# A change to a kernel

A Trainium2 kernel in Tile for eight cores. Each change is traced through the code before it is run; then its result is given, and at the end why.

## The inputs

From the reference program:

~~~python
D_MODEL = 1024
BATCH = 1
SEQ = 1024
DEPTH = 1
GRID_W = 64
CTX_LEN = 256
EPS = 1e-6
RG_WIDTH = D_MODEL
RG_BLOCKS = 16
RG_BLOCK = RG_WIDTH // RG_BLOCKS
RG_C = 8.0
CONV_W = 4
CONV_PAD_LEFT = 2
ML_WIDTH = D_MODEL
ML_HEADS = 4
ML_HEAD_DIM = ML_WIDTH // ML_HEADS
ML_QKV_BLOCK = 4
ML_CHUNK = 64
N_IN = 2 * RG_WIDTH + 2 * ML_WIDTH + 2 * D_MODEL
D_FF = int(math.ceil(8 * D_MODEL / 3 / 256)) * 256
kernel_name = "hybrid_rglru_mlstm_dit_block"
~~~

The reference program's inputs, by name, type and shape, before any split over the cores:

~~~text
x: bfloat16 [1, 1024, 1024]
c: bfloat16 [1, 1024]
ctx: bfloat16 [1, 256, 1024]
c_ctx: bfloat16 [1024]
w_mod: bfloat16 [1, 1024, 6144]
b_mod: bfloat16 [1, 6144]
norm1_g: bfloat16 [1, 1024]
norm2_g: bfloat16 [1, 1024]
w_in: bfloat16 [1, 1024, 6144]
rg_conv_w: bfloat16 [1, 4, 1024]
rg_conv_b: bfloat16 [1, 1024]
rg_wa: bfloat16 [1, 2, 16, 64, 64]
rg_ba: bfloat16 [1, 2, 1024]
rg_wx: bfloat16 [1, 2, 16, 64, 64]
rg_bx: bfloat16 [1, 2, 1024]
rg_lambda: bfloat16 [1, 2, 1024]
ml_conv_w: bfloat16 [1, 4, 1024]
ml_conv_b: bfloat16 [1, 1024]
ml_wq: bfloat16 [1, 256, 4, 4]
ml_wk: bfloat16 [1, 256, 4, 4]
ml_wv: bfloat16 [1, 256, 4, 4]
ml_wi: bfloat16 [1, 2, 3072, 4]
ml_bi: bfloat16 [1, 2, 4]
ml_wf: bfloat16 [1, 2, 3072, 4]
ml_bf: bfloat16 [1, 2, 4]
ml_norm_g: bfloat16 [1, 1024]
ml_skip: bfloat16 [1, 1024]
w_branch_rg: bfloat16 [1, 1024, 1024]
w_branch_ml: bfloat16 [1, 1024, 1024]
w_out: bfloat16 [1, 1024, 1024]
w_ffn_in: bfloat16 [1, 1024, 5632]
w_ffn_out: bfloat16 [1, 2816, 1024]
final_norm_g: bfloat16 [1024]
~~~

## The kernel

This version passes the check below. Parts that the changes do not touch are left out, as marked.

~~~python
from contextlib import ExitStack
import ml_dtypes
import numpy as np
import concourse.bass as bass
import concourse.tile as tile
from concourse import mybir
BF = mybir.dt.bfloat16
F32 = mybir.dt.float32
FR = mybir.dt.float32r
AF = mybir.ActivationFunctionType
ALU = mybir.AluOpType
AX = mybir.AxisListType
ET = mybir.EngineType
ALL = ("core_a", "core_b", "hbm")
PAIR = ("core_a", "core_b")
GROUP = [list(range(8))]
EPS = 1e-6
NEG = -1.0e30
NJ = 11
D_FF = 2816
def input_shard_spec():
    return {
        "w_mod": (None, None, ALL),
        "b_mod": (None, ALL),
        "rg_conv_w": (None, None, ALL),
        "rg_conv_b": (None, ALL),
        "rg_wa": (None, None, ALL, None, None),
        "rg_wx": (None, None, ALL, None, None),
        "rg_ba": (None, None, ALL),
        "rg_bx": (None, None, ALL),
        "rg_lambda": (None, None, ALL),
        "ml_bi": (None, "hbm", PAIR),
        "ml_bf": (None, "hbm", PAIR),
        "ml_norm_g": (None, ALL),
        "ml_skip": (None, ALL),
    }
def _consts():
# ... lines 38 to 41 left out
    for d in range(2):
        ok = (i[:, None] <= i[None, :]) if d == 0 else (i[:, None] >= i[None, :])
        f32[d, :, 0:128] = ok
        f32[d, 127 if d == 0 else 0, 128:256] = 1.0
        p = np.array([0, 1] + [2 + n for n in range(8)]) if d == 0 else np.array([1, 0] + [9 - n for n in range(8)])
        before = p[:, None] < p[None, :]
# ... lines 48 to 50 left out
        b16[d, :, 0:512] = np.tile(mst.T, (1, 4))
        b16[d, :, 512:1024] = np.tile(mst, (1, 4))
# ... lines 53 to 58 left out
def kernel(tc, ins, outs):
    nc = tc.nc
    V, S, P, T, Y = nc.vector, nc.scalar, nc.gpsimd, nc.tensor, nc.sync
    pid = nc.partition_id()
# ... lines 63 to 70 left out
    with es:
        ps = es.enter_context(tc.psum_pool(name="ps", bufs=8))
        K = es.enter_context(tc.sbuf_pool(name="keep", bufs=1))
        A = es.enter_context(tc.sbuf_pool(name="arena", bufs=1))
        def bank(dt=F32, shape=None):
            return ps.tile(shape or [128, 512], dt, name="bank", tag="bank")
        def at(kb, shape, dt, name, bufs=None):
            return A.tile(shape, dt, name=name, offset=int(kb * 1024), bufs=bufs)
        def exchange(dst, src, stream, **pat):
            with tc.collective(replica_groups=GROUP, shared_outs=[dst], sems=1, stream=stream) as cc:
                (r,) = cc.sems
                inc = cc.remote_dma_broadcast_einops(dst, src, remote_sem=r, **pat)
                cc.wait_inc(r, inc, acquire=[dst])
        hp = pid // 2
        x_t = at(12, [128, 1024], BF, "x_t")
        Y.dma_start(out=x_t[:], in_=ins["x"][0].rearrange("(r c) e -> c r e", c=64)[bass.ds(pid * 8, 8), :, :])
        cx_t = at(14, [32, 1024], BF, "cx_t")
        Y.dma_start(out=cx_t[:], in_=ins["ctx"][0, bass.ds(pid * 32, 32), :])
        cst = K.tile([128, 288], BF, name="cst")
        S.dma_start(out=cst[:], in_=t_cs[:, :])
        identb, onesb, bmask = cst[:, 0:128], cst[:, 128:256], cst[:, 256:288]
        va = K.tile([128, 128], BF, name="va")
        V.memset(va[:], 0.0)
        S.dma_start(out=va[0:8, :], in_=ins["c"][0].rearrange("(k p) -> k p", p=128))
        S.dma_start(out=va[8:16, :], in_=ins["c_ctx"][:].rearrange("(k p) -> k p", p=128))
        Y.dma_start(out=va[16:22, :], in_=ins["b_mod"][0].rearrange("(k p) -> k p", p=128))
        Y.dma_start(out=va[22:30, :], in_=ins["norm1_g"][0].rearrange("(k p) -> k p", p=128))
        wm = at(0, [128, 8, 768], BF, "wm")
        wmv = ins["w_mod"][0].rearrange("(k p) n -> p k n", p=128)
        for q in range(2):
            Y.dma_start(out=wm[:, 4 * q : 4 * q + 4], in_=wmv[:, 4 * q : 4 * q + 4])
        S.dma_start(out=va[30:38, :], in_=ins["norm2_g"][0].rearrange("(k p) -> k p", p=128))
        S.dma_start(out=va[38:46, :], in_=ins["final_norm_g"][:].rearrange("(k p) -> k p", p=128))
        identf = K.tile([128, 128], F32, name="identf")
        S.dma_start(out=identf[:], in_=t_ci[:, :])
        win = ins["w_in"][0].rearrange("(k p) n -> p k n", p=128)
        w1 = at(18, [128, 8, 256], BF, "w1")
        Y.dma_start(out=w1[:], in_=win[:, :, bass.ds(hp * 256 + 2048, 256)])
        w1r = at(22, [128, 8, 128], BF, "w1r")
        Y.dma_start(out=w1r[:], in_=win[:, :, bass.ds(pid * 128, 128)])
        vb = K.tile([128, 128], BF, name="vb")
        V.memset(vb[:], 0.0)
        for b in range(2):
            Y.dma_start(out=vb[4 + 4 * b : 8 + 4 * b, :], in_=ins["ml_conv_w"][0, :, bass.ds(hp * 256 + b * 128, 128)])
        Y.dma_start(out=vb[13:15, :], in_=ins["ml_conv_b"][0, bass.ds(hp * 256, 256)].rearrange("(b n) -> b n", b=2))
        Y.dma_start(out=vb[0:4, :], in_=ins["rg_conv_w"][0])
        Y.dma_start(out=vb[12:13, :], in_=ins["rg_conv_b"][:, :])
        Y.dma_start(out=vb[15:17, :], in_=ins["rg_ba"][0])
        Y.dma_start(out=vb[17:19, :], in_=ins["rg_bx"][0])
        Y.dma_start(out=vb[19:21, :], in_=ins["rg_lambda"][0])
        Y.dma_start(out=vb[21:22, :], in_=ins["ml_norm_g"][:, :])
        Y.dma_start(out=vb[22:23, :], in_=ins["ml_skip"][:, :])
        w4 = K.tile([128, 3, 2, 4], BF, name="w4")
        for q, nm in enumerate(("ml_wq", "ml_wk", "ml_wv")):
            for b in range(2):
                Y.dma_start(out=w4[:, q, b, :], in_=ins[nm][0, bass.ds(hp * 64 + b * 32, 32)].rearrange("n i o -> (n i) o"))
        wgt = K.tile([128, 2, 3, 2, 2, 4], BF, name="wgt")
        for g, nm in enumerate(("ml_wi", "ml_wf")):
            for q in range(3):
                for b in range(2):
                    Y.dma_start(
                        out=wgt[:, g, q, b, :, :],
                        in_=ins[nm][0, :, bass.ds(hp * 256 + b * 128 + q * 1024, 128), :].rearrange("d c h -> c d h"),
                    )
        gbias = K.tile([128, 2], BF, name="gbias")
        Y.dma_start(out=gbias[:, 0:1], in_=ins["ml_bi"][0, 0, :].partition_broadcast(128))
        Y.dma_start(out=gbias[:, 1:2], in_=ins["ml_bf"][0, 0, :].partition_broadcast(128))
        rgw = at(41, [128, 2, 2, 128], BF, "rgw")
        V.memset(rgw[:], 0.0)
        for g, nm in enumerate(("rg_wa", "rg_wx")):
            for b in range(2):
                Y.dma_start(
                    out=rgw[b * 64 : b * 64 + 64, :, g, b * 64 : b * 64 + 64],
                    in_=ins[nm][0, :, b].rearrange("d i o -> i d o"),
                )
        w2 = at(108, [128, 8, 4, 128], BF, "w2")
        for b, base in enumerate((1024, 3072, 4096, 5120)):
            Y.dma_start(out=w2[:, :, b, :], in_=win[:, :, bass.ds(pid * 128 + base, 128)])
        dcf = at(44, [128, 366], F32, "dcf")
        Y.dma_start(out=dcf[:], in_=t_cf[bass.ds(d * 128, 128), :])
        dcb = at(46, [128, 1024], BF, "dcb")
        Y.dma_start(out=dcb[:], in_=t_cb[bass.ds(d * 128, 128), :])
        epsf = K.tile([128, 1], F32, name="epsf")
        V.memset(epsf[:], EPS)
        onesf = K.tile([128, 128], F32, name="onesf")
        V.memset(onesf[:], 1.0)
        mine = K.tile([128, 8, 160], BF, name="mine")
        gat = at(88, [128, 2, 8, 4, 160], BF, "gat")
        for h in range(2):
            pt = bank(BF, [128, 4, 160])
            for k in range(4):
                kk = 4 * h + k
                T.transpose(pt[:, k, 0:128], x_t[:, kk * 128 : kk * 128 + 128], identb)
                T.transpose(pt[:, k, 128:160], cx_t[:, kk * 128 : kk * 128 + 128], identb[0:32, 0:32])
            V.tensor_copy(mine[:, 4 * h : 4 * h + 4, :], pt[:])
            exchange(
                gat[:, h].rearrange("p r k t -> p r (k t)"),
                mine[:, 4 * h : 4 * h + 4, :].rearrange("p k t -> p (k t)"),
                f"x{h}",
                repeat="R p f -> S p R f",
            )
        xT = mine[:, :, 0:128]
        pv = bank(BF, [128, 128])
        T.transpose(pv[:], va[:], identb)
        vA = K.tile([128, 128], F32, name="vA")
        V.tensor_copy(vA[:], pv[:])
        sil = K.tile([128, 8, 2], BF, name="sil")
        S.activation(sil[:].rearrange("p k c -> p c k"), vA[:, 0:16].rearrange("p (c k) -> p c k", c=2), AF.Silu)
        ss = K.tile([128, 2], F32, name="ss")
        V.memset(ss[:], 1.0)
        junk = at(26, [128, 1024], BF, "junk")
        S.activation(junk[:], x_t[:], AF.Square, accum_out=ss[:, 0:1])
        junk2 = at(28, [32, 1024], BF, "junk2")
        V.scalar_tensor_tensor(junk2[:], cx_t[:], 1.0, cx_t[:], op0=ALU.mult, op1=ALU.mult, accum_out=ss[0:32, 1:2])
        mmine = K.tile([128, 14], F32, name="mmine")
        rs = mmine[:, 12:14]
        S.activation(rs, ss[:], AF.Sqrt, scale=1.0 / 1024, bias=epsf[:])
        V.reciprocal(rs, rs)
        pm = bank()
        for j in range(6):
            for k in range(8):
                T.matmul(pm[:, 2 * j : 2 * j + 2], wm[:, k, j * 128 : (j + 1) * 128], sil[:, k, :], start=(k == 0), stop=(k == 7))
        V.tensor_tensor(
            mmine[:, 0:12].rearrange("p (j c) -> p j c", c=2),
            pm[:, 0:12].rearrange("p (j c) -> p j c", c=2),
            vA[:, 16:22].unsqueeze(2).to_broadcast([128, 6, 2]),
            op=ALU.add,
        )
        mall = K.tile([128, 8, 14], F32, name="mall")
        exchange(mall[:], mmine[:], "mods", repeat="R p f -> S p R f")
        pvb = bank(BF, [128, 128])
        T.transpose(pvb[:], vb[:], identb)
        vB = K.tile([128, 128], F32, name="vB")
        V.tensor_copy(vB[:], pvb[:])
        kap = K.tile([128, 2], F32, name="kap")
        S.activation(kap[:], vB[:, 19:21], AF.Exp, scale=-1.0)
        S.activation(kap[:], kap[:], AF.Ln, bias=1.0)
        nkap = K.tile([128, 2], F32, name="nkap")
        V.tensor_scalar(nkap[:], kap[:], -4.0, None, op0=ALU.mult)
        V.tensor_scalar(kap[:], kap[:], 4.0, None, op0=ALU.mult)
        hb = K.tile([128, 4], F32, name="hb")
        V.tensor_scalar(hb[:], vB[:, 15:19], 0.5, None, op0=ALU.mult)
        ngh = K.tile([128, 2], F32, name="ngh")
        V.tensor_scalar(ngh[:], vB[:, 21:23], 0.5, None, op0=ALU.mult)
        gbf = K.tile([128, 2], F32, name="gbf")
        V.tensor_copy(gbf[:], gbias[:])
        cdr = at(36, [128, 4, 128], BF, "cdr")
        cdm = at(32, [128, 2, 4, 128], FR, "cdm")
        for b in range(2):
            for j in range(4):
# ... lines 221 to 235 left out
        for q in range(3):
            for b in range(2):
                T.transpose(pbt[:, 2 * q + b, :], bd[q][b], identb)
        bdt = at(38.5, [128, 6, 128], BF, "bdt")
        V.tensor_copy(bdt[:], pbt[:])
        pqk = bank()
        for b in range(2):
            T.matmul(pqk[:, b * 128 : (b + 1) * 128], bdt[:, b, :], bdt[:, 2 + b, :], start=True, stop=True)
        mqk = at(40, [128, 2, 128], FR, "mqk")
        V.tensor_scalar(mqk[:], pqk[:, 0:256].rearrange("p (b n) -> p b n", b=2), 1.0 / 16, None, op0=ALU.mult)
        bdv = at(43, [128, 2, 128], FR, "bdv")
        for b in range(2):
            V.tensor_copy(bdv[:, b, :], bd[2][b])
        wgo = K.tile([128, 3, 2, 4, 2, 2], BF, name="wgo")
        for g in range(2):
            for b in range(2):
                for q in range(3):
                    V.tensor_scalar(
                        wgo[:, q, b, :, :, g],
                        wgt[:, g, q, b].rearrange("p d h -> p h d"),
                        1.0 / 32 if q == 1 else 0.5,
                        None,
                        op0=ALU.mult,
# ... lines 259 to 261 left out
        for b in range(2):
            T.matmul(pg[:, 32 * b : 32 * b + 16], bdt[:, b, :], wgf[:, 0, b, :], start=True, stop=False)
            T.matmul(pg[:, 32 * b : 32 * b + 16], bdt[:, 2 + b, :], wgf[:, 1, b, :], start=False, stop=True)
            T.matmul(pg[:, 32 * b + 16 : 32 * b + 32], bdt[:, 4 + b, :], wgf[:, 2, b, :], start=True, stop=True)
        gxu = K.tile([128, 64], FR, name="gxu")
        V.tensor_copy(gxu[:], pg[:, 0:64])
        gat32 = at(48, [128, 8, 1280], FR, "gat32")
        for k in range(8):
            (V.tensor_copy if k % 2 else S.copy)(gat32[:, k, 0:1024].rearrange("p (r t) -> p r t", r=8), gat[:, k // 4, :, k % 4, 0:128])
            (V.tensor_copy if k % 2 else S.copy)(gat32[:, k, 1024:1280].rearrange("p (r t) -> p r t", r=8), gat[:, k // 4, :, k % 4, 128:160])
        mvt = K.tile([128, 8, 12], F32, name="mvt")
        V.tensor_copy(mvt[:], mall[:, :, 0:12])
        mv = mvt[:].rearrange("p r (i c) -> p (r i) c", c=2)
        g1n, g2n, gfn = vA[:, 22:30], vA[:, 30:38], vA[:, 38:46]
        s1 = K.tile([128, 8, 2], F32, name="s1")
        for c in range(2):
            V.scalar_tensor_tensor(s1[:, :, c], mv[:, 8:16, c], 1.0, g1n, op0=ALU.add, op1=ALU.mult)
        shb = K.tile([128, 8, 2], BF, name="shb")
        V.tensor_copy(shb[:], mv[:, 0:8, :])
        wl = at(116, [128, 8, 256], FR, "wl")
        wc = at(124, [128, 8, 256], FR, "wc")
        wlr = at(132, [128, 8, 128], BF, "wlr")
        wcr = at(134, [128, 8, 128], BF, "wcr")
        for k in range(8):
            V.tensor_scalar(wl[:, k], w1[:, k], s1[:, k, 0:1], None, op0=ALU.mult)
            S.activation(wc[:, k], w1[:, k], AF.Copy, scale=s1[:, k, 1:2])
        for k in range(8):
            P.tensor_scalar(wlr[:, k], w1r[:, k], s1[:, k, 0:1], None, op0=ALU.mult)
            P.tensor_scalar(wcr[:, k], w1r[:, k], s1[:, k, 1:2], None, op0=ALU.mult)
        s2 = K.tile([128, 8], F32, name="s2")
        V.scalar_tensor_tensor(s2[:], mv[:, 32:40, 0], 1.0, g2n, op0=ALU.add, op1=ALU.mult)
        gate1h = K.tile([128, 8], F32, name="gate1h")
        V.tensor_scalar(gate1h[:], mv[:, 16:24, 0], 0.5, None, op0=ALU.mult)
        sh2, gate2 = mv[:, 24:32, 0], mv[:, 40:48, 0]
        rsb = at(183.5, [128, 1280], F32, "rsb")
        ub = at(136, [128, 2, 1288], FR, "ub")
        rb = at(188.5, [128, 1288], BF, "rb")
        z8 = K.tile([128, 8], F32, name="z8")
        P.memset(z8[:], 0.0)
        for t in (ub[:, 0], ub[:, 1], rb[:]):
            P.tensor_copy(t[:, 0:2], z8[:, 0:2])
            P.tensor_copy(t[:, 1026:1029], z8[:, 0:3])
            P.tensor_copy(t[:, 1285:1288], z8[:, 0:3])
        def evac(o, hh):
            n = 256 if hh == 2 else 512
            t = at(191.25, [128, 512], F32, "ev", bufs=2)
            V.tensor_tensor(t[:, 0:n], o[:, 0:n], rsb[:, 512 * hh : 512 * hh + n], op=ALU.mult)
            return t[:, 0:n]
        def proj(b, hh):
            n = 256 if hh == 2 else 512
            o = bank()
            for k in range(8):
                if b < 2:
                    T.matmul(o[:, 0:n], (wc if hh == 2 else wl)[:, k, b * 128 : b * 128 + 128], gat32[:, k, 512 * hh : 512 * hh + n], start=(k == 0), stop=(k == 7))
                else:
                    rhs = gat[:, k // 4, :, k % 4, 128:160] if hh == 2 else gat[:, k // 4, 4 * hh : 4 * hh + 4, k % 4, 0:128]
                    T.matmul(o[:, 0:n], (wcr if hh == 2 else wlr)[:, k, :], rhs, start=(k == 0), stop=(k == 7))
            return o
        def proj_out(o, b, hh):
            t = evac(o, hh)
            bi = bias[:, b, (1 if hh == 2 else 0) : (2 if hh == 2 else 1)]
            if hh == 2:
                dst = ub[:, b, 1029:1285] if b < 2 else rb[:, 1029:1285]
                S.activation(dst, t, AF.Identity, bias=bi)
            elif b < 2:
                S.activation(ub[:, b, 2 + 512 * hh : 2 + 512 * hh + 512], t, AF.Identity, bias=bi)
            else:
                dst = rb[:, 2:1026].rearrange("p (r c) -> p c r", c=64)[:, 32 * hh : 32 * hh + 32, :]
                S.activation(dst, t.rearrange("p (c r) -> p c r", r=16), AF.Identity, bias=bi)
        for h in range(2):
            o = bank()
            for r_ in range(4):
                T.matmul(o[:, r_ * 128 : (r_ + 1) * 128], mall[:, 4 * h + r_, 12:13].to_broadcast([128, 128]), identf[:], start=True, stop=True)
            V.tensor_copy(rsb[:, 512 * h : 512 * h + 512], o[:])
        o = bank()
        for r_ in range(8):
            T.matmul(o[:, r_ * 32 : (r_ + 1) * 32], mall[0:32, r_, 13:14].to_broadcast([32, 128]), identf[0:32, 0:32], start=True, stop=True)
        V.tensor_copy(rsb[:, 1024:1280], o[:, 0:256])
        pb = bank()
        for b in range(3):
            for k in range(8):
                wsrc = w1[:, k, b * 128 : b * 128 + 128] if b < 2 else w1r[:, k, :]
                T.matmul(pb[:, 2 * b : 2 * b + 2], wsrc, shb[:, k, :], start=(k == 0), stop=(k == 7))
        bias = K.tile([128, 3, 2], F32, name="bias")
        V.tensor_copy(bias[:], pb[:, 0:6].rearrange("p (j c) -> p j c", c=2))
        def mat(kb, nm, name):
            t = at(kb, [128, 8, 1024], BF, name)
            for h in range(4):
                Y.dma_start(out=t[:, 2 * h : 2 * h + 2], in_=ins[nm][0].rearrange("(k p) n -> p k n", p=128)[:, 2 * h : 2 * h + 2])
            return t
        fsrc = ins["w_ffn_in"][0].rearrange("(k p) n -> p k n", p=128)
        fofs = [88, 96, 104, 48, 56, 64, 72, 80, 120, 128, 0]
        wfi = {}
        def ffn_in(j):
            t = at(fofs[j], [128, 8, 2, 256], BF, f"wfi{j}")
            for g in range(2):
                Y.dma_start(out=t[:, :, g, :], in_=fsrc[:, :, g * D_FF + 256 * j : g * D_FF + 256 * j + 256])
            wfi[j] = t
        gofs = [8, 16, 24, 32, 40, 112]
        wfo = {}
        def ffn_out(j):
            n = 4 if j < 5 else 2
            t = at(gofs[j], [128, n, 1024], BF, f"wfo{j}")
            for a in range(0, n, 2):
                r0 = 512 * j + 128 * a
                Y.dma_start(out=t[:, a : a + 2, :], in_=ins["w_ffn_out"][0, r0 : r0 + 256, :].rearrange("(a p) n -> p a n", p=128))
            wfo[j] = t
        wbr = mat(0, "w_branch_rg", "wbr")
        wbm = mat(16, "w_branch_ml", "wbm")
        for b in range(2):
            for hh in (0, 1, 2):
                proj_out(proj(b, hh), b, hh)
        def conv(buf, i, seg):
            o = bank()
            base, n = (1027, 256) if seg == 2 else (512 * seg, 512)
            for j in range(4):
                T.matmul(o[:, 0:n], cdr[:, j, :] if i == 0 else cdm[:, i - 1, j, :], buf[:, base + j : base + j + n], start=(j == 0), stop=(j == 3))
            return o, n
        segpos = {0: 256, 1: 768, 2: 0}
        xc = at(146.25, [128, 2, 1280], FR, "xc")
        xcb = at(156.25, [128, 2, 1280], BF, "xcb")
        def mlconv(b):
            for seg in (0, 1, 2):
                o, n = conv(ub[:, b], 1 + b, seg)
                p0 = segpos[seg]
                S.activation(xc[:, b, p0 : p0 + n], o[:, 0:n], AF.Silu, bias=mlcb[:, b : b + 1])
                P.tensor_copy(xcb[:, b, p0 : p0 + n], xc[:, b, p0 : p0 + n])
        mlconv(0)
        proj_out(proj(2, 0), 2, 0)
        mlconv(1)
        for hh in (1, 2):
            proj_out(proj(2, hh), 2, hh)
        pgt = bank()
        for c in range(10):
            u0 = 1029 + 128 * c if c < 2 else 2 + 128 * (c - 2)
            for b in range(2):
                T.matmul(pgt[:, c * 16 : c * 16 + 16], xc[:, b, c * 128 : (c + 1) * 128], gxu[:, 32 * b : 32 * b + 16], start=(b == 0), stop=False)
                T.matmul(pgt[:, c * 16 : c * 16 + 16], ub[:, b, u0 : u0 + 128], gxu[:, 32 * b + 16 : 32 * b + 32], start=False, stop=(b == 1))
        gpm = K.tile([128, 8, 10, 2], F32, name="gpm")
        V.tensor_copy(gpm[:], pgt[:, 0:160].rearrange("p (c s g) -> p s c g", s=8, g=2))
        gpa = K.tile([128, 8, 20], F32, name="gpa")
        exchange(gpa[:], gpm[:].rearrange("p s c g -> p s (c g)"), "gates", rearrange="R p S f -> S p R f")
        pb = bank()
        for b in range(4):
            for k in range(8):
                T.matmul(pb[:, 2 * b : 2 * b + 2], w2[:, k, b, :], shb[:, k, :], start=(k == 0), stop=(k == 7))
        bias2 = K.tile([128, 4], F32, name="bias2")
        V.tensor_copy(bias2[:], pb[:, 0:8:2])
        halfb = K.tile([128, 4], F32, name="halfb")
        V.tensor_scalar(halfb[:], bias2[:], 0.5, None, op0=ALU.mult)
        w2s = w2
        for k in range(8):
            P.tensor_scalar(w2s[:, k], w2[:, k], s1[:, k, 0:1], None, op0=ALU.mult)
        big = at(48, [128, 8, 1280], F32, "big")
        xr = big[:, 6, :]
        xrb = at(188.5, [128, 1280], BF, "xrb")
        for seg in (2, 0, 1):
            o, n = conv(rb[:], 0, seg)
            p0 = segpos[seg]
            S.activation(xr[:, p0 : p0 + n], o[:, 0:n], AF.Identity, bias=rgcb)
        P.tensor_copy(xrb[:], xr)
        qt = at(161.25, [128, 2, 1024], FR, "qt")
        for b in range(2):
            for hh in range(2):
# ... lines 426 to 447 left out
        hdd = [big[:, 7, :], big[:, 0, :]]
        def rg_tanh(dd):
            for g in range(2):
                for p0, n in ((0, 256), (256, 512), (768, 512)):
                    o = bank()
                    T.matmul(o[:, 0:n], rgw[:, dd, g, :], xrb[:, p0 : p0 + n], start=True, stop=True)
                    S.activation(th[dd][:, g, p0 : p0 + n], o[:, 0:n], AF.Tanh, scale=0.5, bias=hb[:, 2 * g + dd : 2 * g + dd + 1])
        def rg1(dd):
            thr, thi = th[dd][:, 0, :], th[dd][:, 1, :]
            S.activation(ta, thr, AF.Tanh, scale=kap[:, dd : dd + 1], bias=kap[:, dd : dd + 1])
            S.activation(aa, thr, AF.Exp, scale=nkap[:, dd : dd + 1], bias=nkap[:, dd : dd + 1])
            P.tensor_tensor(thr, aa, aa, op=ALU.mult)
        def rg2(dd):
            thr, thi = th[dd][:, 0, :], th[dd][:, 1, :]
            V.scalar_tensor_tensor(thr, thr, 1.0, ta, op0=ALU.add, op1=ALU.mult)
            S.activation(ta, thr, AF.Sqrt, scale=0.25)
            V.scalar_tensor_tensor(thi, thi, 1.0, xr, op0=ALU.add, op1=ALU.mult)
            P.tensor_tensor(thi, thi, ta, op=ALU.mult)
        def rg3(dd):
            thi, hd = th[dd][:, 1, :], hdd[dd]
            if dd == 0:
                V.tensor_tensor_scan(hd, aa, thi, 0.0, op0=ALU.mult, op1=ALU.add)
            else:
                V.tensor_tensor_scan(hd[:, 255::-1], aa[:, 255::-1], thi[:, 255::-1], 0.0, op0=ALU.mult, op1=ALU.add)
                V.tensor_tensor_scan(hd[:, 1279:255:-1], aa[:, 1279:255:-1], thi[:, 1279:255:-1], hd[:, 0:1], op0=ALU.mult, op1=ALU.add)
        rg_tanh(0)
        rg_tanh(1)
# ... lines 475 to 478 left out
        def lat_proj(b, hh):
            o = bank()
            for k in range(8):
                T.matmul(o[:], w2s[:, k, b, :], gat[:, k // 4, 4 * hh : 4 * hh + 4, k % 4, 0:128], start=(k == 0), stop=(k == 7))
            return evac(o, hh)
        bun = at(136, [128, 8, 5, 128], BF, "bun")
        def fill_thm(hh):
            S.activation(thm[:, 512 * hh : 512 * hh + 512], lat_proj(1, hh), AF.Tanh, scale=0.5, bias=halfb[:, 1:2])
        def fill_g(g, hh):
            o = lat_proj(2 + g, hh)
            S.activation(bun[:, 4 * hh : 4 * hh + 4, 2 + g, :], o.rearrange("p (s t) -> p s t", s=4), AF.Tanh, scale=0.5, bias=halfb[:, 2 + g : 3 + g])
        def fill_gel(hh):
            S.activation(gel[:, 512 * hh : 512 * hh + 512], lat_proj(0, hh), AF.Gelu_apprx_tanh, bias=bias2[:, 0:1])
        fill_thm(0)
# ... lines 493 to 496 left out
        gs = K.tile([128, 20], F32, name="gs")
        V.tensor_reduce(gs[:], gpa[:].rearrange("p r f -> p f r"), axis=AX.X, op=ALU.add)
        gv = gs[:].rearrange("p (c g) -> p c g", g=2)
        li = K.tile([128, 10], F32, name="li")
        V.tensor_scalar(li[:], gv[:, :, 0], gbf[:, 0:1], None, op0=ALU.add)
        fx = K.tile([128, 10], F32, name="fx")
        V.tensor_scalar(fx[:], gv[:, :, 1], gbf[:, 1:2], None, op0=ALU.add)
        sp = K.tile([128, 10], F32, name="sp")
# ... lines 505 to 507 left out
        lf = K.tile([128, 10], F32, name="lf")
# ... lines 509 to 511 left out
        totb = K.tile([10, 128], F32, name="totb")
# ... lines 513 to 517 left out
        Bc = K.tile([128, 10], F32, name="Bc")
        V.tensor_copy(Bc[:], o2[:, 0:10])
        Gc = K.tile([128, 10], F32, name="Gc")
        V.tensor_tensor(Gc[:], li[:], Bc[:], op=ALU.subtract)
        Ml = K.tile([128, 10], F32, name="Ml")
# ... lines 523 to 533 left out
        Mend = K.tile([128, 10], F32, name="Mend")
        V.tensor_copy(Mend[:], o[:, 0:10])
        mx = K.tile([128, 10, 10], F32, name="mx")
        V.tensor_tensor(mx[:], pbm, Mend[:].unsqueeze(1).to_broadcast([128, 10, 10]), op=ALU.add)
        Mp = K.tile([128, 10], F32, name="Mp")
        V.tensor_reduce(Mp[:], mx[:], axis=AX.X, op=ALU.max)
        V.tensor_scalar(Mp[:], Mp[:], 0.0, None, op0=ALU.max)
        Mi = K.tile([128, 10], F32, name="Mi")
        V.tensor_tensor(Mi[:], Mp[:], Mend[:], op=ALU.max)
        Mt = K.tile([128, 10], F32, name="Mt")
        V.tensor_tensor(Mt[:], Mp[:], Ml[:], op=ALU.max)
        nMt = K.tile([128, 10], F32, name="nMt")
        V.tensor_scalar(nMt[:], Mt[:], -1.0, None, op0=ALU.mult)
        D = K.tile([128, 4, 10], F32, name="D")
# ... lines 548 to 555 left out
        W = at(124, [128, 8, 128], BF, "W")
        PT = W
        for hh in range(2):
# ... lines 559 to 563 left out
        for hh in range(2):
# ... lines 565 to 590 left out
        for i in range(10):
# ... lines 592 to 601 left out
            if i >= 2:
# ... lines 603 to 607 left out
                dn = K.tile([128, 1], F32, name="dn", bufs=2)
# ... lines 609 to 620 left out
        H = at(116, [128, 8, 256], BF, "H")
# ... lines 622 to 751 left out
~~~

## The check

Each version is built for the chip and then run in the instruction-level simulator with its race detector on. The run must end, and the outputs must be finite and agree with the reference within bounds. A version can fail by a data race, a semaphore race, a deadlock, NaN or inf, wrong values, a read of memory that it has not written, or a refusal by the build. The simulator fills memory that was never written with NaN and refuses most reads of bytes that still belong to an earlier tile. Tile gives a tile its slot at its first write; tiles of one tag take their slots in the order in which the code first writes them, while other ready work may be reordered; a deadlock over slots is found when the kernel is built. The race detector takes semaphore waits and drains, with what follows from them, as order. Queue order serves between TensorE's matmuls and transposes, except in the row-tile case below; on another engine it does not order a compute instruction's write after an earlier compute instruction's read, whatever the distance. It also counts as data races, when nothing orders them, two engines on one PSUM bank and 32-partition quadrant, reads included; two matmuls from different row tiles of one tiling mode into one bank and quadrant; and two Pool instructions in which different Q7 cores both read or both write the same 16 partitions, the cores being counted from each operand's start partition. A wait on an engine's compute instruction covers its earlier compute instructions. Most reads of SBUF or PSUM bytes last written under another tensor's name are refused, padding included.

## Change 1, to the kernel above

~~~diff
--- before.py
+++ after.py
@@ -20,8 +20,6 @@
 D_FF = 2816
 def input_shard_spec():
     return {
-        "w_mod": (None, None, ALL),
-        "b_mod": (None, ALL),
         "rg_conv_w": (None, None, ALL),
         "rg_conv_b": (None, ALL),
         "rg_wa": (None, None, ALL, None, None),
@@ -82,9 +80,10 @@
                 inc = cc.remote_dma_broadcast_einops(dst, src, remote_sem=r, **pat)
                 cc.wait_inc(r, inc, acquire=[dst])
         hp = pid // 2
-        x_t = at(12, [128, 1024], BF, "x_t")
-        Y.dma_start(out=x_t[:], in_=ins["x"][0].rearrange("(r c) e -> c r e", c=64)[bass.ds(pid * 8, 8), :, :])
-        cx_t = at(14, [32, 1024], BF, "cx_t")
+        x_t = K.tile([128, 1024], BF, name="x_t")
+        xv = ins["x"][0].rearrange("(r c) e -> c r e", c=64)
+        Y.dma_start(out=x_t[:], in_=xv[bass.ds(pid * 8, 8), :, :])
+        cx_t = at(22, [32, 1024], BF, "cx_t")
         Y.dma_start(out=cx_t[:], in_=ins["ctx"][0, bass.ds(pid * 32, 32), :])
         cst = K.tile([128, 288], BF, name="cst")
         S.dma_start(out=cst[:], in_=t_cs[:, :])
@@ -93,26 +92,27 @@
         V.memset(va[:], 0.0)
         S.dma_start(out=va[0:8, :], in_=ins["c"][0].rearrange("(k p) -> k p", p=128))
         S.dma_start(out=va[8:16, :], in_=ins["c_ctx"][:].rearrange("(k p) -> k p", p=128))
-        Y.dma_start(out=va[16:22, :], in_=ins["b_mod"][0].rearrange("(k p) -> k p", p=128))
-        Y.dma_start(out=va[22:30, :], in_=ins["norm1_g"][0].rearrange("(k p) -> k p", p=128))
-        wm = at(0, [128, 8, 768], BF, "wm")
+        wmA = at(24, [128, 8, 256], BF, "wmA")
         wmv = ins["w_mod"][0].rearrange("(k p) n -> p k n", p=128)
-        for q in range(2):
-            Y.dma_start(out=wm[:, 4 * q : 4 * q + 4], in_=wmv[:, 4 * q : 4 * q + 4])
-        S.dma_start(out=va[30:38, :], in_=ins["norm2_g"][0].rearrange("(k p) -> k p", p=128))
-        S.dma_start(out=va[38:46, :], in_=ins["final_norm_g"][:].rearrange("(k p) -> k p", p=128))
+        Y.dma_start(out=wmA[:], in_=wmv[:, :, bass.ds(pid * 256, 256)])
+        S.dma_start(out=va[16:18, :], in_=ins["b_mod"][0, bass.ds(pid * 256, 256)].rearrange("(k p) -> k p", p=128))
+        S.dma_start(out=va[22:30, :], in_=ins["norm1_g"][0].rearrange("(k p) -> k p", p=128))
         identf = K.tile([128, 128], F32, name="identf")
         S.dma_start(out=identf[:], in_=t_ci[:, :])
+        xa = at(0, [128, 10, 1024], BF, "xa")
         win = ins["w_in"][0].rearrange("(k p) n -> p k n", p=128)
-        w1 = at(18, [128, 8, 256], BF, "w1")
-        Y.dma_start(out=w1[:], in_=win[:, :, bass.ds(hp * 256 + 2048, 256)])
-        w1r = at(22, [128, 8, 128], BF, "w1r")
+        w1 = at(28, [128, 8, 256], BF, "w1")
+        for s in range(10):
+            if s == 4:
+                Y.dma_start(out=w1[:], in_=win[:, :, bass.ds(hp * 256 + 2048, 256)])
+            Y.dma_start(out=xa[:, s, :], in_=xv[8 * s : 8 * s + 8, :, :] if s < 8 else ins["ctx"][0, 128 * (s - 8) : 128 * (s - 7), :])
+        w1r = at(156.25, [128, 8, 128], BF, "w1r")
         Y.dma_start(out=w1r[:], in_=win[:, :, bass.ds(pid * 128, 128)])
         vb = K.tile([128, 128], BF, name="vb")
         V.memset(vb[:], 0.0)
         for b in range(2):
-            Y.dma_start(out=vb[4 + 4 * b : 8 + 4 * b, :], in_=ins["ml_conv_w"][0, :, bass.ds(hp * 256 + b * 128, 128)])
-        Y.dma_start(out=vb[13:15, :], in_=ins["ml_conv_b"][0, bass.ds(hp * 256, 256)].rearrange("(b n) -> b n", b=2))
+            S.dma_start(out=vb[4 + 4 * b : 8 + 4 * b, :], in_=ins["ml_conv_w"][0, :, bass.ds(hp * 256 + b * 128, 128)])
+        S.dma_start(out=vb[13:15, :], in_=ins["ml_conv_b"][0, bass.ds(hp * 256, 256)].rearrange("(b n) -> b n", b=2))
         Y.dma_start(out=vb[0:4, :], in_=ins["rg_conv_w"][0])
         Y.dma_start(out=vb[12:13, :], in_=ins["rg_conv_b"][:, :])
         Y.dma_start(out=vb[15:17, :], in_=ins["rg_ba"][0])
@@ -122,16 +122,14 @@
         Y.dma_start(out=vb[22:23, :], in_=ins["ml_skip"][:, :])
         w4 = K.tile([128, 3, 2, 4], BF, name="w4")
         for q, nm in enumerate(("ml_wq", "ml_wk", "ml_wv")):
-            for b in range(2):
-                Y.dma_start(out=w4[:, q, b, :], in_=ins[nm][0, bass.ds(hp * 64 + b * 32, 32)].rearrange("n i o -> (n i) o"))
-        wgt = K.tile([128, 2, 3, 2, 2, 4], BF, name="wgt")
+            Y.dma_start(out=w4[:, q], in_=ins[nm][0, bass.ds(hp * 64, 64)].rearrange("(b n) i o -> (n i) b o", b=2))
+        wgt = K.tile([128, 2, 2, 3, 2, 4], BF, name="wgt")
         for g, nm in enumerate(("ml_wi", "ml_wf")):
-            for q in range(3):
-                for b in range(2):
-                    Y.dma_start(
-                        out=wgt[:, g, q, b, :, :],
-                        in_=ins[nm][0, :, bass.ds(hp * 256 + b * 128 + q * 1024, 128), :].rearrange("d c h -> c d h"),
-                    )
+            for q in range(2):
+                Y.dma_start(
+                    out=wgt[:, g, q],
+                    in_=ins[nm][0, q].rearrange("(q r) h -> q r h", q=3)[:, bass.ds(hp * 256, 256), :].rearrange("q (b c) h -> c q b h", b=2),
+                )
         gbias = K.tile([128, 2], BF, name="gbias")
         Y.dma_start(out=gbias[:, 0:1], in_=ins["ml_bi"][0, 0, :].partition_broadcast(128))
         Y.dma_start(out=gbias[:, 1:2], in_=ins["ml_bf"][0, 0, :].partition_broadcast(128))
@@ -143,6 +141,11 @@
                     out=rgw[b * 64 : b * 64 + 64, :, g, b * 64 : b * 64 + 64],
                     in_=ins[nm][0, :, b].rearrange("d i o -> i d o"),
                 )
+        Y.dma_start(out=va[18:22, :], in_=ins["b_mod"][0, bass.ds(pid * 512 + 2048, 512)].rearrange("(k p) -> k p", p=128))
+        Y.dma_start(out=va[30:38, :], in_=ins["norm2_g"][0].rearrange("(k p) -> k p", p=128))
+        Y.dma_start(out=va[38:46, :], in_=ins["final_norm_g"][:].rearrange("(k p) -> k p", p=128))
+        wmB = at(146.25, [128, 8, 512], BF, "wmB")
+        Y.dma_start(out=wmB[:], in_=wmv[:, :, bass.ds(pid * 512 + 2048, 512)])
         w2 = at(108, [128, 8, 4, 128], BF, "w2")
         for b, base in enumerate((1024, 3072, 4096, 5120)):
             Y.dma_start(out=w2[:, :, b, :], in_=win[:, :, bass.ds(pid * 128 + base, 128)])
@@ -154,50 +157,43 @@
         V.memset(epsf[:], EPS)
         onesf = K.tile([128, 128], F32, name="onesf")
         V.memset(onesf[:], 1.0)
-        mine = K.tile([128, 8, 160], BF, name="mine")
-        gat = at(88, [128, 2, 8, 4, 160], BF, "gat")
-        for h in range(2):
-            pt = bank(BF, [128, 4, 160])
-            for k in range(4):
-                kk = 4 * h + k
-                T.transpose(pt[:, k, 0:128], x_t[:, kk * 128 : kk * 128 + 128], identb)
-                T.transpose(pt[:, k, 128:160], cx_t[:, kk * 128 : kk * 128 + 128], identb[0:32, 0:32])
-            V.tensor_copy(mine[:, 4 * h : 4 * h + 4, :], pt[:])
-            exchange(
-                gat[:, h].rearrange("p r k t -> p r (k t)"),
-                mine[:, 4 * h : 4 * h + 4, :].rearrange("p k t -> p (k t)"),
-                f"x{h}",
-                repeat="R p f -> S p R f",
-            )
-        xT = mine[:, :, 0:128]
         pv = bank(BF, [128, 128])
-        T.transpose(pv[:], va[:], identb)
+        T.transpose(pv[0:128, 0:30], va[0:30, :], identb[0:30, 0:30])
         vA = K.tile([128, 128], F32, name="vA")
-        V.tensor_copy(vA[:], pv[:])
+        V.tensor_copy(vA[:, 0:30], pv[:, 0:30])
         sil = K.tile([128, 8, 2], BF, name="sil")
         S.activation(sil[:].rearrange("p k c -> p c k"), vA[:, 0:16].rearrange("p (c k) -> p c k", c=2), AF.Silu)
         ss = K.tile([128, 2], F32, name="ss")
         V.memset(ss[:], 1.0)
-        junk = at(26, [128, 1024], BF, "junk")
+        junk = at(173.25, [128, 1024], BF, "junk")
         S.activation(junk[:], x_t[:], AF.Square, accum_out=ss[:, 0:1])
-        junk2 = at(28, [32, 1024], BF, "junk2")
+        junk2 = at(175.25, [32, 1024], BF, "junk2")
         V.scalar_tensor_tensor(junk2[:], cx_t[:], 1.0, cx_t[:], op0=ALU.mult, op1=ALU.mult, accum_out=ss[0:32, 1:2])
-        mmine = K.tile([128, 14], F32, name="mmine")
-        rs = mmine[:, 12:14]
+        mmine = K.tile([128, 6], F32, name="mmine")
+        rs = mmine[:, 4:6]
         S.activation(rs, ss[:], AF.Sqrt, scale=1.0 / 1024, bias=epsf[:])
         V.reciprocal(rs, rs)
-        pm = bank()
-        for j in range(6):
+        def mods(wt, nj, dst, brow):
+            pm = bank()
+            for j in range(nj):
+                for k in range(8):
+                    T.matmul(pm[:, 2 * j : 2 * j + 2], wt[:, k, j * 128 : (j + 1) * 128], sil[:, k, :], start=(k == 0), stop=(k == 7))
+            V.tensor_tensor(
+                dst.rearrange("p (j c) -> p j c", c=2),
+                pm[:, 0 : 2 * nj].rearrange("p (j c) -> p j c", c=2),
+                vA[:, brow : brow + nj].unsqueeze(2).to_broadcast([128, nj, 2]),
+                op=ALU.add,
+            )
+        mods(wmA, 2, mmine[:, 0:4], 16)
+        mall = K.tile([128, 8, 6], F32, name="mall")
+        exchange(mall[:], mmine[:], "mods", repeat="R p f -> S p R f")
+        gat32 = at(48, [128, 8, 1280], FR, "gat32")
+        gat = at(88, [128, 8, 1280], BF, "gat")
+        for s in range(10):
+            pt = bank(BF, [128, 8, 128])
             for k in range(8):
-                T.matmul(pm[:, 2 * j : 2 * j + 2], wm[:, k, j * 128 : (j + 1) * 128], sil[:, k, :], start=(k == 0), stop=(k == 7))
-        V.tensor_tensor(
-            mmine[:, 0:12].rearrange("p (j c) -> p j c", c=2),
-            pm[:, 0:12].rearrange("p (j c) -> p j c", c=2),
-            vA[:, 16:22].unsqueeze(2).to_broadcast([128, 6, 2]),
-            op=ALU.add,
-        )
-        mall = K.tile([128, 8, 14], F32, name="mall")
-        exchange(mall[:], mmine[:], "mods", repeat="R p f -> S p R f")
+                T.transpose(pt[:, k, :], xa[:, s, k * 128 : k * 128 + 128], identb)
+            (V.tensor_copy if s % 2 else S.copy)(gat32[:, :, 128 * s : 128 * s + 128], pt[:])
         pvb = bank(BF, [128, 128])
         T.transpose(pvb[:], vb[:], identb)
         vB = K.tile([128, 128], F32, name="vB")
@@ -252,7 +248,7 @@
                 for q in range(3):
                     V.tensor_scalar(
                         wgo[:, q, b, :, :, g],
-                        wgt[:, g, q, b].rearrange("p d h -> p h d"),
+                        wgt[:, g, :, q, b].rearrange("p d h -> p h d"),
                         1.0 / 32 if q == 1 else 0.5,
                         None,
                         op0=ALU.mult,
@@ -265,12 +261,8 @@
             T.matmul(pg[:, 32 * b + 16 : 32 * b + 32], bdt[:, 4 + b, :], wgf[:, 2, b, :], start=True, stop=True)
         gxu = K.tile([128, 64], FR, name="gxu")
         V.tensor_copy(gxu[:], pg[:, 0:64])
-        gat32 = at(48, [128, 8, 1280], FR, "gat32")
-        for k in range(8):
-            (V.tensor_copy if k % 2 else S.copy)(gat32[:, k, 0:1024].rearrange("p (r t) -> p r t", r=8), gat[:, k // 4, :, k % 4, 0:128])
-            (V.tensor_copy if k % 2 else S.copy)(gat32[:, k, 1024:1280].rearrange("p (r t) -> p r t", r=8), gat[:, k // 4, :, k % 4, 128:160])
-        mvt = K.tile([128, 8, 12], F32, name="mvt")
-        V.tensor_copy(mvt[:], mall[:, :, 0:12])
+        mvt = K.tile([128, 8, 4], F32, name="mvt")
+        V.tensor_copy(mvt[:], mall[:, :, 0:4])
         mv = mvt[:].rearrange("p r (i c) -> p (r i) c", c=2)
         g1n, g2n, gfn = vA[:, 22:30], vA[:, 30:38], vA[:, 38:46]
         s1 = K.tile([128, 8, 2], F32, name="s1")
@@ -278,21 +270,14 @@
             V.scalar_tensor_tensor(s1[:, :, c], mv[:, 8:16, c], 1.0, g1n, op0=ALU.add, op1=ALU.mult)
         shb = K.tile([128, 8, 2], BF, name="shb")
         V.tensor_copy(shb[:], mv[:, 0:8, :])
-        wl = at(116, [128, 8, 256], FR, "wl")
-        wc = at(124, [128, 8, 256], FR, "wc")
-        wlr = at(132, [128, 8, 128], BF, "wlr")
-        wcr = at(134, [128, 8, 128], BF, "wcr")
+        wl = at(116, [128, 8, 384], FR, "wl")
+        wc = at(161.25, [128, 8, 384], FR, "wc")
         for k in range(8):
-            V.tensor_scalar(wl[:, k], w1[:, k], s1[:, k, 0:1], None, op0=ALU.mult)
-            S.activation(wc[:, k], w1[:, k], AF.Copy, scale=s1[:, k, 1:2])
+            V.tensor_scalar(wl[:, k, 0:256], w1[:, k], s1[:, k, 0:1], None, op0=ALU.mult)
+            S.activation(wc[:, k, 0:256], w1[:, k], AF.Copy, scale=s1[:, k, 1:2])
         for k in range(8):
-            P.tensor_scalar(wlr[:, k], w1r[:, k], s1[:, k, 0:1], None, op0=ALU.mult)
-            P.tensor_scalar(wcr[:, k], w1r[:, k], s1[:, k, 1:2], None, op0=ALU.mult)
-        s2 = K.tile([128, 8], F32, name="s2")
-        V.scalar_tensor_tensor(s2[:], mv[:, 32:40, 0], 1.0, g2n, op0=ALU.add, op1=ALU.mult)
-        gate1h = K.tile([128, 8], F32, name="gate1h")
-        V.tensor_scalar(gate1h[:], mv[:, 16:24, 0], 0.5, None, op0=ALU.mult)
-        sh2, gate2 = mv[:, 24:32, 0], mv[:, 40:48, 0]
+            P.tensor_scalar(wl[:, k, 256:384], w1r[:, k], s1[:, k, 0:1], None, op0=ALU.mult)
+            P.tensor_scalar(wc[:, k, 256:384], w1r[:, k], s1[:, k, 1:2], None, op0=ALU.mult)
         rsb = at(183.5, [128, 1280], F32, "rsb")
         ub = at(136, [128, 2, 1288], FR, "ub")
         rb = at(188.5, [128, 1288], BF, "rb")
@@ -311,11 +296,7 @@
             n = 256 if hh == 2 else 512
             o = bank()
             for k in range(8):
-                if b < 2:
-                    T.matmul(o[:, 0:n], (wc if hh == 2 else wl)[:, k, b * 128 : b * 128 + 128], gat32[:, k, 512 * hh : 512 * hh + n], start=(k == 0), stop=(k == 7))
-                else:
-                    rhs = gat[:, k // 4, :, k % 4, 128:160] if hh == 2 else gat[:, k // 4, 4 * hh : 4 * hh + 4, k % 4, 0:128]
-                    T.matmul(o[:, 0:n], (wcr if hh == 2 else wlr)[:, k, :], rhs, start=(k == 0), stop=(k == 7))
+                T.matmul(o[:, 0:n], (wc if hh == 2 else wl)[:, k, b * 128 : b * 128 + 128], gat32[:, k, 512 * hh : 512 * hh + n], start=(k == 0), stop=(k == 7))
             return o
         def proj_out(o, b, hh):
             t = evac(o, hh)
@@ -331,11 +312,11 @@
         for h in range(2):
             o = bank()
             for r_ in range(4):
-                T.matmul(o[:, r_ * 128 : (r_ + 1) * 128], mall[:, 4 * h + r_, 12:13].to_broadcast([128, 128]), identf[:], start=True, stop=True)
+                T.matmul(o[:, r_ * 128 : (r_ + 1) * 128], mall[:, 4 * h + r_, 4:5].to_broadcast([128, 128]), identf[:], start=True, stop=True)
             V.tensor_copy(rsb[:, 512 * h : 512 * h + 512], o[:])
         o = bank()
         for r_ in range(8):
-            T.matmul(o[:, r_ * 32 : (r_ + 1) * 32], mall[0:32, r_, 13:14].to_broadcast([32, 128]), identf[0:32, 0:32], start=True, stop=True)
+            T.matmul(o[:, r_ * 32 : (r_ + 1) * 32], mall[0:32, r_, 5:6].to_broadcast([32, 128]), identf[0:32, 0:32], start=True, stop=True)
         V.tensor_copy(rsb[:, 1024:1280], o[:, 0:256])
         pb = bank()
         for b in range(3):
@@ -344,10 +325,18 @@
                 T.matmul(pb[:, 2 * b : 2 * b + 2], wsrc, shb[:, k, :], start=(k == 0), stop=(k == 7))
         bias = K.tile([128, 3, 2], F32, name="bias")
         V.tensor_copy(bias[:], pb[:, 0:6].rearrange("p (j c) -> p j c", c=2))
+        sent = []
+        def bulk(out, in_):
+            t = Y.dma_start(out=out, in_=in_)
+            if len(sent) > 1:
+                tc.add_manual_dep(
+                    t.ins, sent[-2].ins.name, mybir.DependencyInfo(mybir.DependencyClass.Sync, mybir.DependencyReason.DATA), reason="at most two bulk pieces in flight"
+                )
+            sent.append(t)
         def mat(kb, nm, name):
             t = at(kb, [128, 8, 1024], BF, name)
             for h in range(4):
-                Y.dma_start(out=t[:, 2 * h : 2 * h + 2], in_=ins[nm][0].rearrange("(k p) n -> p k n", p=128)[:, 2 * h : 2 * h + 2])
+                bulk(t[:, 2 * h : 2 * h + 2], ins[nm][0].rearrange("(k p) n -> p k n", p=128)[:, 2 * h : 2 * h + 2])
             return t
         fsrc = ins["w_ffn_in"][0].rearrange("(k p) n -> p k n", p=128)
         fofs = [88, 96, 104, 48, 56, 64, 72, 80, 120, 128, 0]
@@ -355,7 +344,7 @@
         def ffn_in(j):
             t = at(fofs[j], [128, 8, 2, 256], BF, f"wfi{j}")
             for g in range(2):
-                Y.dma_start(out=t[:, :, g, :], in_=fsrc[:, :, g * D_FF + 256 * j : g * D_FF + 256 * j + 256])
+                bulk(t[:, :, g, :], fsrc[:, :, g * D_FF + 256 * j : g * D_FF + 256 * j + 256])
             wfi[j] = t
         gofs = [8, 16, 24, 32, 40, 112]
         wfo = {}
@@ -364,13 +353,14 @@
             t = at(gofs[j], [128, n, 1024], BF, f"wfo{j}")
             for a in range(0, n, 2):
                 r0 = 512 * j + 128 * a
-                Y.dma_start(out=t[:, a : a + 2, :], in_=ins["w_ffn_out"][0, r0 : r0 + 256, :].rearrange("(a p) n -> p a n", p=128))
+                bulk(t[:, a : a + 2, :], ins["w_ffn_out"][0, r0 : r0 + 256, :].rearrange("(a p) n -> p a n", p=128))
             wfo[j] = t
         wbr = mat(0, "w_branch_rg", "wbr")
         wbm = mat(16, "w_branch_ml", "wbm")
-        for b in range(2):
-            for hh in (0, 1, 2):
-                proj_out(proj(b, hh), b, hh)
+        for hh, b in ((0, 0), (0, 1), (1, 0), (2, 0), (1, 1), (2, 1)):
+            proj_out(proj(b, hh), b, hh)
+        for k in range(8):
+            P.tensor_copy(gat[:, k, :], gat32[:, k, :])
         def conv(buf, i, seg):
             o = bank()
             base, n = (1027, 256) if seg == 2 else (512 * seg, 512)
@@ -381,7 +371,7 @@
         xc = at(146.25, [128, 2, 1280], FR, "xc")
         xcb = at(156.25, [128, 2, 1280], BF, "xcb")
         def mlconv(b):
-            for seg in (0, 1, 2):
+            for seg in (2, 0, 1):
                 o, n = conv(ub[:, b], 1 + b, seg)
                 p0 = segpos[seg]
                 S.activation(xc[:, b, p0 : p0 + n], o[:, 0:n], AF.Silu, bias=mlcb[:, b : b + 1])
@@ -401,6 +391,25 @@
         V.tensor_copy(gpm[:], pgt[:, 0:160].rearrange("p (c s g) -> p s c g", s=8, g=2))
         gpa = K.tile([128, 8, 20], F32, name="gpa")
         exchange(gpa[:], gpm[:].rearrange("p s c g -> p s (c g)"), "gates", rearrange="R p S f -> S p R f")
+        pvl = bank(BF, [128, 128])
+        T.transpose(pvl[:], va[:], identb)
+        V.tensor_copy(vA[:, 30:46], pvl[:, 30:46])
+        V.tensor_copy(vA[:, 18:22], pvl[:, 18:22])
+        mmB = K.tile([128, 8], F32, name="mmB")
+        mods(wmB, 4, mmB[:], 18)
+        mallB = K.tile([128, 8, 8], F32, name="mallB")
+        exchange(mallB[:], mmB[:], "modsB", repeat="R p f -> S p R f")
+        mvB = mallB[:].rearrange("p r (i c) -> p (r i) c", c=2)
+        s2 = K.tile([128, 8], F32, name="s2")
+        V.scalar_tensor_tensor(s2[:], mvB[:, 16:24, 0], 1.0, g2n, op0=ALU.add, op1=ALU.mult)
+        gate1h = K.tile([128, 8], F32, name="gate1h")
+        V.tensor_scalar(gate1h[:], mvB[:, 0:8, 0], 0.5, None, op0=ALU.mult)
+        sh2, gate2 = mvB[:, 8:16, 0], mvB[:, 24:32, 0]
+        px = bank(BF, [128, 8, 128])
+        xT = K.tile([128, 8, 128], BF, name="xT")
+        for k in range(8):
+            T.transpose(px[:, k, :], x_t[:, k * 128 : (k + 1) * 128], identb)
+        V.tensor_copy(xT[:], px[:])
         pb = bank()
         for b in range(4):
             for k in range(8):
@@ -479,7 +488,7 @@
         def lat_proj(b, hh):
             o = bank()
             for k in range(8):
-                T.matmul(o[:], w2s[:, k, b, :], gat[:, k // 4, 4 * hh : 4 * hh + 4, k % 4, 0:128], start=(k == 0), stop=(k == 7))
+                T.matmul(o[:], w2s[:, k, b, :], gat[:, k, 512 * hh : 512 * hh + 512], start=(k == 0), stop=(k == 7))
             return evac(o, hh)
         bun = at(136, [128, 8, 5, 128], BF, "bun")
         def fill_thm(hh):
~~~

### Trace

1. Hunks in order.
 - `input_shard_spec` drops `w_mod` and `b_mod`, so both arrive whole.
 - `x_t` moves to pool `K`. `cx_t` goes to 22 KiB.
 - `wm` splits into `wmA` (24 KiB) and `wmB` (146.25 KiB). `xa` is new at 0. `w1` moves to 28 and `w1r` to 156.25.
 - Loads of `va` rows 18:22 and 30:46 move later. Some `vb` loads change queue. `w4` and `wgt` loads are merged.
 - The two `x` exchanges, `mine` and `pt` go. `gat32` is now filled from transposes of `xa`, and `gat` becomes [128, 8, 1280].
 - `mods` becomes a helper. `mmine` has 6 columns and `mall` is [128, 8, 6].
 - `wl` and `wc` grow to 384 columns, `wc` at 161.25. `proj` uses one matmul form.
 - `bulk` adds manual dependencies to weight DMAs.
 - Projection and conv orders change. `gat` is copied from `gat32` by Pool.
 - After the gates exchange come `pvl`, `mods(wmB, ...)`, exchange `modsB`, `s2`, `gate1h`, and `xT` from `px`.
 - `lat_proj` indexes the new `gat`.

2. Are the modulation columns still matched? `wmA` takes columns `pid * 256`, two blocks per core, so (r i) = 2r + i covers blocks 0 to 15: shift at 0:8, scale at 8:16, as `shb` and `s1` read. `wmB` takes 2048 + `pid * 512`, four blocks per core, index 4r + i, blocks 16 to 47. Old 16:24, 24:32, 32:40 and 40:48 become 0:8, 8:16, 16:24 and 24:32, which are the slices in `gate1h`, `sh2`, `s2` and `gate2`. The numbers agree.

3. Is `vA` written before each read? `V.tensor_copy(vA[:, 0:30], pv[:, 0:30])` precedes `sil`, `mods(wmA, 2, ..., 16)` reading 16:18, and `g1n` at 22:30. The later copies give 18:22 and 30:46 before `mods(wmB, ..., 18)` and `s2`. The transpose takes `va[0:30, :]` with a 30-square identity; 30 bf16 columns is an even run, so the paired-slot rule for 2-byte transposes in the Trainium skill's PSUM page is kept. The 18:22 DMA stands before this transpose in the code, so the transpose sees it as an ordinary dependency.

4. Do the merged DMAs index the same data? For `w4`, 64 blocks split (b n) with b = 2, n = 32, giving partitions n·4 + i = 128 and a free [2, 4]. For `wgt`, 3072 rows split into q = 3 by 1024; the slice of 256 splits b = 2, c = 128. The destination `wgt[:, g, q]` is [128, 3, 2, 4], and the reader `wgt[:, g, :, q, b]` leaves [p, d, h]. Shapes match.

5. Token order. `xa[:, s]` for s = 0 holds 8 c-values by 16 r-values, 128 partitions; s = 7 holds c 56:64; s = 8, 9 hold context rows 0:128 and 128:256. Each transpose group fills `pt` [128, 8, 128] bf16 = 2048 bytes, one bank, and is copied to columns 128s. Old rank order was also c-major, so `proj` columns 512·hh keep their meaning. `gat[:, k, 512 * hh ...]` in `lat_proj` agrees, and the Pool copies run SBUF to SBUF.

6. Arena intervals in KiB:
 - `xa`: 20480 bytes, 0 to 20.
 - `cx_t`: 22 to 24.
 - `wmA`: 24 to 28.
 - `w1`: 28 to 32.
 - `wl`: 8·384·4 = 12288 bytes, 116 to 128.
 - `wc`: 161.25 to 173.25.
 - `junk`, `junk2`: 173.25 to 177.25.
 - `w1r`: 156.25 to 158.25.
 - `wmB`: 8·512·2 = 8192 bytes, 146.25 to 154.25.

 `wbr` (0 to 16) and `wbm` (16 to 32) overwrite `xa`, `cx_t`, `wmA` and `w1`; the last readers of those all stand earlier in the code. `xcb` (156.25 to 161.25) follows the last reads of `w1r`, which are the Pool scalings and the `pb` matmuls. `qt` at 161.25 follows `proj(2, 2)`, the last reader of `wc`. Those close.

7. `xc` remains: `xc = at(146.25, [128, 2, 1280], FR, "xc")`, 10240 bytes, 146.25 to 156.25. It covers all of `wmB`. Is `wmB` finished before `xc` begins? `xc` is first written in `mlconv(0)` by `S.activation(xc[:, b, p0 : p0 + n], o[:, 0:n], AF.Silu, ...)`. The only read of `wmB` is `mods(wmB, 4, mmB[:], 18)`, which stands after `mlconv(0)`, `mlconv(1)`, `pgt` and the gates exchange. `wmB` is written early by its DMA, so it owns the bytes first. The first write of `xc` must therefore wait for the release of `wmB`, which needs the 32 matmuls in `mods`.

8. Can those matmuls move ahead of `mlconv(0)`? Their data is ready: `sil` and `wmB`. Their output is `pm = bank()`, a tile of tag `bank`. Tiles of that tag are first written in code order. From `mlconv(0)` on, that order is: three conv banks, one for `proj(2, 0)`, three conv banks, two for `proj(2, 1)` and `proj(2, 2)`, `pgt`, `pvl`, `pm`. So `pm` cannot be first written before `pgt`.

9. What does the first write of `pgt` need? With c = 0, b = 0 it is `T.matmul(pgt[:, 0:16], xc[:, 0, 0:128], gxu[:, 0:16], start=True, ...)`. It reads columns 0:128 of `xc`, which `mlconv(0)` with seg 2 writes (`segpos[2]` = 0, n = 256). The circle:
 - `xc` waits for the release of `wmB`.
 - That release waits for the matmuls into `pm`.
 - `pm` waits for the first write of `pgt`.
 - `pgt` waits for `xc`.

 The conv banks also stay occupied, since their only readers are the activations that write `xc`. With eight slots, the six conv banks and the three `proj(2, ...)` banks press on the same tag, but the circle holds without that pressure.

10. Might an omitted line free `wmB` earlier? The omitted ranges lie either before the convolutions or after `mods`, and the printed call to `mods` is a real read of `wmB`, so no unseen line removes it. The fault would not show as stale data, because the first write of `xc` does not get a place while `wmB` is live.

11. Remaining places. `bulk` links each DMA to the one two earlier, a forward chain; taken alone it makes no cycle. `xT` reads `x_t` from `K`, where nothing overlaps it. `big` at 48 is written after the Pool copies that read `gat32`. Growth in `K` is about 1.3 KiB net of `mine`; its total cannot be formed because tiles are left out.

12. Weighing: steps 2 to 6 and 11 leave no fault that stands. Steps 7 to 9 give a cycle that needs no particular timing: overlapping arena slots against the fixed order of bank tiles. It should be met while slots are being assigned, before any simulation. The forecast is a deadlock found by the build.

Verdict before the run: it deadlocks (chance of passing: 4 in 100).

### Result

The version deadlocked.

~~~text
concourse.bass_interp.DeadlockException: Deadlock detected!
Tile wfi0_1360 (needed by I-1361, InstDMACopy from kernel.py::330) is waiting for a slot of tag 'offset=90112 bytes=8192 bufs=1 align_bytes=32' of pool 'arena' (bufs=1); live tiles on the bytes of that tag's free slots: gat_229.
Tile xc_600 (needed by I-607, InstActivation from kernel.py::377) is waiting for a slot of tag 'offset=149760 bytes=10240 bufs=1 align_bytes=32' of pool 'arena' (bufs=1); live tiles on the bytes of that tag's free slots: wmB_174.
If tiles on the same bytes must be live at the same time, give one of them other bytes, for example with offset= or a larger ring window.
Core 0, ins I-608, InstTensorCopy from kernel.py::378 deadlocked waiting for instruction I-607, InstActivation from kernel.py::377 to complete in instruction I-608
Core 0, ins I-615, InstTensorCopy from kernel.py::378 deadlocked waiting for instruction I-614, InstActivation from kernel.py::377 to complete in instruction I-615
Core 0, ins I-681, InstMatmult from kernel.py::388 deadlocked waiting for instruction I-607, InstActivation from kernel.py::377 to complete in instruction I-681
Core 0, ins I-682, InstMatmult from kernel.py::389 deadlocked waiting for instruction I-681, InstMatmult from kernel.py::388 to start in instruction I-682
Core 0, ins I-683, InstMatmult from kernel.py::388 deadlocked waiting for instruction I-640, InstActivation from kernel.py::377 to complete in instruction I-683
Core 0, ins I-683, InstMatmult from kernel.py::388 deadlocked waiting for instruction I-6
~~~

## Trying a fix

Steps 7 to 9 found this. `xc_600`, tag offset 149760 (146.25 KiB), waits for live `wmB_174`; I-607 is its activation at line 377, and matmul I-681 at line 388 waits for I-607. The message is cut. `wmB` needs bytes outside `xc`; 128 to 136, vacated by the old `wc`, `wlr` and `wcr`, hold it exactly.

~~~diff
--- before.py
+++ after.py
@@ -145,5 +145,5 @@
         Y.dma_start(out=va[30:38, :], in_=ins["norm2_g"][0].rearrange("(k p) -> k p", p=128))
         Y.dma_start(out=va[38:46, :], in_=ins["final_norm_g"][:].rearrange("(k p) -> k p", p=128))
-        wmB = at(146.25, [128, 8, 512], BF, "wmB")
+        wmB = at(128, [128, 8, 512], BF, "wmB")
         Y.dma_start(out=wmB[:], in_=wmv[:, :, bass.ds(pid * 512 + 2048, 512)])
         w2 = at(108, [128, 8, 4, 128], BF, "w2")
~~~

At 128 to 136 KiB, `wmB` lies between the end of `wl` (128) and the start of `ub` (136), so `xc` no longer waits for `mods`, and the late modulation keeps its place. Arena extent and bank order do not change. A left-out tile on these bytes between the DMA and `mods` is unlikely, since `wc`, `wlr` and `wcr` filled them before. The wait of `wfi0` for `gat` looks like a consequence, but the `bulk` chain through left-out calls could hide a second fault. Chance of passing: 80 in 100.

The patched version was refused by the build.

~~~text
ValueError: Unable to balance aps with more than 3 dims for APs wgt_157 and ml_wi with shapes [128, 6, 1, 4] and [128, 3, 2, 4]; aps [[96, 128], [4, 6], [1, 1], [1, 4]] and [[4, 128], [4096, 3], [512, 2], [1, 4]]
Generated at kernel.py:129
ant_traceback:   File "test.py", line 546, in test_kernel
_ret = kernel(tc, ins, outs)
File "kernel.py", line 129, in kernel
Y.dma_start(
I-158:  SP DMACopy wait:S[DMAHW2_88]>=64 out=[sym_ap(wgt_157), R64[SP_bcreg0_lo:SP_bcreg0_hi]] in=[sym_ap(ml_wi), R64[SP_bcreg0_lo:SP_bcreg0_hi]] queue=qSPDynamicHW mode=Copy oob_is_err=True cce_op=AluOpType.bypass single_packet=False ant_dge_precooked=False  update:S[DMAHW2_88]+=16 layer=timed_kernel
~~~

### A second try, on top of the first

The first patch removed the deadlock; a refusal that it hid now shows. Line 129 is the merged `wgt` load. Its source has the dims [4, 128], [4096, 3], [512, 2], [1, 4]: channel, part, half, head. Steps 4096, 512 and 4 do not chain, so all four stay. The destination's free elements are contiguous, 96 per partition row over both `g` and `d`, but matching the source's breaks still makes four dims, and the message allows three. Step 4 checked only the shapes and the element order. A repair must drop one dim. Splitting on `b` leaves [4, 128], [4096, 3], [1, 4] against [96, 128], [8, 3], [1, 4], with eight loads, where splitting on the three parts needs twelve. The `w4` load has [4, 128], [512, 2], [1, 4], and each `xa` load from `x` [1024, 8], [65536, 16], [1, 1024]: three each.

~~~diff
--- before.py
+++ after.py
@@ -127,8 +127,9 @@
         for g, nm in enumerate(("ml_wi", "ml_wf")):
             for q in range(2):
-                Y.dma_start(
-                    out=wgt[:, g, q],
-                    in_=ins[nm][0, q].rearrange("(q r) h -> q r h", q=3)[:, bass.ds(hp * 256, 256), :].rearrange("q (b c) h -> c q b h", b=2),
-                )
+                for b in range(2):
+                    Y.dma_start(
+                        out=wgt[:, g, q, :, b, :],
+                        in_=ins[nm][0, q].rearrange("(q r) h -> q r h", q=3)[:, bass.ds(hp * 256 + b * 128, 128), :].rearrange("q c h -> c q h"),
+                    )
         gbias = K.tile([128, 2], BF, name="gbias")
         Y.dma_start(out=gbias[:, 0:1], in_=ins["ml_bi"][0, 0, :].partition_broadcast(128))
~~~

Each load now carries 128 by 3 by 4 elements on both sides in three dims, and the eight loads fill all of `wgt` in the layout that `wgt[:, g, :, q, b]` reads. The other printed merged loads stay within three dims, and no space or bank changes. What remains is what no run has reached yet: races, values, and the new matmul and Pool forms. These were traced without a fault, but the left-out lines keep some risk. Chance of passing: 77 in 100.

The patched version passed the check.

The pass confirms both patches for the check: `wmB` on 128 to 136 KiB ends the cycle, and the `wgt` loads build with three dims. That cures both faults and keeps the late `mods`. That those bytes were free rested partly on left-out lines. It gives up part of the load merging: eight `wgt` loads against four. The patched version was not run on a chip.

## Why change 1 failed

Two rules decide the deadlock. Of overlapping tiles placed by offset, the later one waits for the last use of the tile written first, and by the check's statement tiles of tag `bank` are first written in code order. Before the change `wm` lay at 0 and was read ahead of the convolutions.

The rule behind the second fault is in the refusal: a DMA whose two sides, once matched, need more than three dims is not built. The old `wgt` loads took one part and one half each, leaving channel, direction and head.

On a chip. The build stops while the instructions are being ordered, so no program exists and nothing reaches a chip.

The trace in hindsight. Steps 7 to 9 decided the first run. Recounted: `wmB` 146.25 to 154.25, `xc` 146.25 to 156.25, 4 · 8 = 32 matmuls, nine banks from `mlconv(0)` to before `pgt`, `K` growth 1280 bytes. Step 11 left the total of `K` open because tiles are left out; the patched version builds, so it fits.

Step 4 compared the shapes and the order of the merged `wgt` load but did not count its dims, so the trace named no second fault, and step 12 was wrong that steps 2 to 6 and 11 leave no fault that stands. The first run could not show it, and the second did. The last run settles values and races for the patched version under the check.

To carry over. When a change places a new early-loaded tile on bytes that a later tile uses, check that its last reader can run before that later tile's first write, including the order in which its output's pool tag must be first written. When it merges DMAs, count the dims left on each side after contiguous ones are joined, as well as comparing the shapes.
